# A change to a kernel

A Trainium2 kernel in Tile. Each change is traced through the code before it is run; then its result is given, and at the end why.

## The inputs

From the reference program:

~~~python
D_MODEL = 1024
BATCH = 1
SEQ = 256
DEPTH = 2
CTX_LEN = 256
GRID_W = 64
F32 = jnp.float32
NORM_EPS = 1e-6
N_BRANCH = 4
BRANCH_W = D_MODEL // N_BRANCH
A_HD = 64
A_HEADS = BRANCH_W // A_HD
A_W = A_HEADS * A_HD
A_DECAY_R = 32
A_AAA_R = 32
A_GATE_R = 64
A_GN_EPS = 64e-5
A_COLS = (A_W, A_W, A_W, A_DECAY_R, A_DECAY_R, A_AAA_R, A_AAA_R, A_GATE_R)
A_IN = sum(A_COLS)
B_DK = 64
B_DV = 64
B_HEADS = BRANCH_W // B_DV
B_QK = B_HEADS * B_DK
B_VW = B_HEADS * B_DV
B_CONV = 7
B_CHUNK = 64
B_COLS = (B_QK, B_QK, B_VW, B_HEADS, B_HEADS, B_HEADS, B_HEADS, B_VW)
B_IN = sum(B_COLS)
C_DV = 64
C_HEADS = BRANCH_W // C_DV
C_DK = C_DV // 2
C_QK = C_HEADS * C_DK
C_VW = C_HEADS * C_DV
C_GATE_R = 16
C_GATE_NORM = 16.0
C_CHUNK = 64
C_COLS = (C_QK, C_QK, C_VW, C_GATE_R, C_GATE_R, C_VW)
C_IN = sum(C_COLS)
D_HD = 64
D_HEADS = BRANCH_W // D_HD
D_KV_HEADS = 2
WINDOW = 128
BLOCK = 128
ROPE_BASE = 10000.0
D_COLS = (D_HEADS * D_HD, D_KV_HEADS * D_HD, D_KV_HEADS * D_HD)
~~~

The reference program's inputs, by name, type and shape:

~~~text
x: float32 [1, 256, 1024]
c: float32 [1, 1024]
ctx: float32 [1, 256, 1024]
c_ctx: float32 [1024]
ada_w: float32 [2, 1024, 6144]
ada_b: float32 [2, 6144]
norm_g: float32 [2, 4, 1024]
w_in: float32 [2, 1024, 7408]
gate_b: float32 [2, 4, 1024]
w_branch: float32 [2, 4, 256, 1024]
w_out: float32 [2, 1024, 1024]
rwkv_mu: float32 [2, 960]
rwkv_w0: float32 [2, 2, 256]
rwkv_w2: float32 [2, 2, 32, 256]
rwkv_a0: float32 [2, 2, 256]
rwkv_a2: float32 [2, 2, 32, 256]
rwkv_g2: float32 [2, 64, 256]
rwkv_kk: float32 [2, 256]
rwkv_ka: float32 [2, 256]
rwkv_rk: float32 [2, 4, 64]
rwkv_ln_g: float32 [2, 256]
rwkv_ln_b: float32 [2, 256]
gdn_conv: float32 [2, 7, 768]
gdn_a_log: float32 [2, 2, 4]
gdn_dt_bias: float32 [2, 2, 4]
gdn_norm_g: float32 [2, 64]
gla_gw2: float32 [2, 2, 16, 128]
gla_gb: float32 [2, 2, 128]
gla_norm_g: float32 [2, 64]
attn_sink: float32 [2, 4]
ffn_w1: float32 [2, 1024, 5632]
ffn_w2: float32 [2, 2816, 1024]
~~~

## The kernel

This version passes the check below. Parts that the changes do not touch are left out, as marked.

~~~python
import numpy as np
from contextlib import ExitStack, contextmanager
import concourse.bass as bass
import concourse.tile as tile
from concourse import mybir
F32 = mybir.dt.float32
F32R = mybir.dt.float32r
ACTF = mybir.ActivationFunctionType
ALU = mybir.AluOpType
AX = mybir.AxisListType
MARKS = None
PSUM = bass.MemoryType.PSUM
DRAM = bass.MemoryType.DRAM
D = 1024
WB = {"m": (2, 1, 1), "f": (2, 2, 2), "s": (6, 2, 0)}
T = 512
KD = 8
DEPTH = 2
FH = 2816
# ... lines 20 to 24 left out
R_CONV, R_NG0, R_NG2, R_GB, R_GLAB, R_GDNG, R_GLAG, R_DT, R_AL = 26, 68, 76, 84, 116, 118, 119, 120, 121
# ... lines 26 to 95 left out
def bc(ap, shape, axis):
    return ap.unsqueeze(axis).to_broadcast(shape)
class Kern:
    def __init__(self, tc, A, out, dbg=None):
        self.tc, self.nc, self.A, self.out, self.dbgd = tc, tc.nc, A, out, dbg or {}
        self.es = ExitStack()
        self.uid = 0
        self.last = None
    def nm(self, s="t"):
        self.uid += 1
        return f"{s}_{self.uid}"
# ... lines 107 to 109 left out
    def pool(self, name, bufs=1, space=None, es=None, side=None):
        kw = {} if space is None else {"space": space}
        if side:
            kw["side"] = side
        if space is None or space == PSUM:
            kw["reuse_waits"] = "tile"
        return (es or self.es).enter_context(self.tc.tile_pool(name=self.nm(name), bufs=bufs, **kw))
# ... lines 117 to 133 left out
    def act(self, out, in_, func, bias=0.0, scale=1.0, acc=None):
        kw = {} if acc is None else {"accum_out": acc}
        return self.nc.scalar.activation(out=out, in_=in_, func=func, bias=bias, scale=scale, **kw)
    def sig(self, out, in_, nbias=0.0, scale=1.0, shift=0.0):
        self.act(out, in_, ACTF.Exp, scale=-scale, bias=nbias)
        self.act(out, out, ACTF.Ln, bias=1.0)
        self.act(out, out, ACTF.Exp, scale=-1.0, bias=shift)
    def cp(self, out, in_, scale=1.0):
        return self.nc.scalar.activation(out=out, in_=in_, func=ACTF.Copy, scale=scale)
    def tt(self, out, a, b, op=ALU.mult, eng=None):
        return (eng or self.nc.vector).tensor_tensor(out=out, in0=a, in1=b, op=op)
    def ts(self, out, a, s1, s2=None, op0=ALU.mult, op1=None, eng=None):
        kw = {} if op1 is None else {"op1": op1}
        return (eng or self.nc.vector).tensor_scalar(out=out, in0=a, scalar1=s1, scalar2=s2, op0=op0, **kw)
    def stt(self, out, a, s, b, op0=ALU.mult, op1=ALU.mult):
        return self.nc.vector.scalar_tensor_tensor(out=out, in0=a, scalar=s, in1=b, op0=op0, op1=op1)
    def mm(self, out, lhsT, rhs, start=True, stop=True, skip=False):
        self.last = self.nc.tensor.matmul(out, lhsT=lhsT, rhs=rhs, start=start, stop=stop, skip_group_check=skip)
    def mmT(self, out, in_, idn):
# ... lines 153 to 162 stand in the diff
        for k in ("idn", "ones"):
            self.const(k, self.cst)
        self.zero = self.cst.tile([128, 128], F32R, name="zero")
        nc.gpsimd.memset(self.zero.bitcast(F32), 0.0)
        self.wp = self.pool("wp", 3)
        self.dram = self.pool("dram", 1, DRAM)
# ... lines 169 to 174 left out
    def load_params(self, l, pool, tmp):
# ... lines 176 to 179 left out
        def rows(r, src, n):
            dm(out=PR[r:r + n, :], in_=src.rearrange("(r p) -> r p", p=128))
# ... lines 182 to 202 left out
        P = pool.tile([128, 128], F32, name=self.nm("P"))
        nc.vector.tensor_copy(P, pt[:, 0:128])
        Q = pool.tile([128, 64], F32, name=self.nm("Q"))
# ... lines 206 to 210 left out
        self.P, self.Q = P, Q
    def shift_mix(self, ps, mi, out, q0, tmp, rows=128):
# ... lines 213 to 216 left out
        src = ps[0:rows, 0:n * 256].rearrange("p (s t) -> p s t", t=256)
# ... lines 218 to 224 left out
        self.act(out, in_, ACTF.Ln, bias=self.eps(eps, out), scale=scale)
        self.act(out, out, ACTF.Exp, scale=-0.5)
# ... lines 227 to 240 left out
    def tri_inverse(self, st, TT, tmp, step=lambda n=1: None):
# ... lines 242 to 294 left out
        for d in range(2):
            for p in range(2):
                r = p * 64 + 32 * d
                for b in range(2):
                    o = TT(d, b)[r:r + 32, :, q_of(1 - d)]
                    src = pw[r:r + 32, b * 8:b * 8 + 8, :]
# ... lines 301 to 304 left out
    def rwkv(self, l, getp, misc, y, full, other=lambda: None):
        nc, P, Q = self.nc, self.P, self.Q
        q0 = 0 if full else 256
        qs = 0 if full else 4
        c3 = lambda z: z.rearrange("p (n i) -> p n i", i=64)
        fl = lambda z: z.rearrange("p n i -> p (n i)")
        rws = [slice(0, 64), slice(64, 128)]
        with ExitStack() as es:
            main = self.pool("rw", 1, es=es)
            AR = main.tile([128, 2, 2, 8, 2, 64], F32, name=self.nm("AR"))
            XR = main.tile([128, 2, 2, 2, 8, 64], F32, name=self.nm("XR"))
# ... lines 316 to 337 left out
            for b in range(2):
# ... lines 339 to 356 left out
                for d in range(2):
# ... lines 358 to 372 left out
                    lo, hi = slice(0, 64), slice(1, 65)
# ... lines 374 to 388 left out
                    pr = c3(self.ps())
                    for p in range(2):
                        rw, ro = rws[p], rws[1 - p]
                        stn = lambda n: BK[rw, n, p:p + 2, :].rearrange("p m i -> p (m i)")
                        XL = tmp.tile([128, 8, 64], F32, tag="XL", name=self.nm("XL"), bufs=2)
                        for hf in range(2):
# ... lines 395 to 397 left out
                            for n4 in range(4):
                                n = hf * 4 + n4
                                self.mm(pp[:, n4, 0:mc], stn(n), AR[rw, d, b, n, 0:mc])
                            self.tt(XL[:, h4], pp[:, :, 0], bc(rmask[:, d, 0], [128, 4, 64], 1))
                            if mc == 2:
                                self.tt(XR[:, d, b, p, h4], pp[:, :, 1], bc(rmask[:, d, 1], [128, 4, 64], 1))
                        self.tri_put(st, d, b, p, XL[rw])
                        for n in range(8):
                            self.mm(pr[rw, n], XL[ro, n], Vo[ro, b, n])
                        pt = c3(self.ps())
                        for n in range(8):
                            self.mmT(pt[:, n], stn(n), self.c["idn"][rw, rw])
                        self.cp(BKt[:, d, b, p], pt)
                    self.cp(R0[:, d, b], pr)
                qq = slice(q0, T)
                self.tt(kds[0][:, qq], kds[0][:, qq], kds[1][:, qq], ALU.add, eng=nc.gpsimd)
                self.stt(kds[0][:, qq], kds[0][:, qq], P[:, R_RK + b:R_RK + b + 1], r[:, qq])
# ... lines 415 to 419 left out
            step = self.side(og)
            e2 = ExitStack()
            t2 = self.pool("rwi", 1, es=e2)
            self.mark("rtri%d" % l)
            self.tri_inverse(st, lambda d, b: TT[:, d, b], t2, step)
# ... lines 425 to 434 stand in the diff
                for d in range(2):
                    with HP():
                        n = ORD[d][s]
                        UV = ch.tile([128, 2, 2, 64], F32, tag=f"UV{d}", name=self.nm("UV"))
                        for p in range(2):
                            nc.gpsimd.tensor_copy(UV[rws[1 - p], :, p], Vo[rws[1 - p], :, n])
# ... lines 441 to 453 stand in the diff
                        nc.vector.tensor_copy(UV[0:64, :, 0], pu[0:64])
# ... lines 455 to 461 stand in the diff
                            ei = n if d == 0 else (7 if n == 0 else n - 1)
                            Zn = ch.tile([128, 2, 64], F32, tag=f"Z{d}", name=self.nm("Z"))
                            for b in range(2):
                                if s == 0:
                                    self.ts(Zn[:, b], pz[:, b], E[:, d, b, ei:ei + 1])
                                else:
                                    self.stt(Zn[:, b], pz[:, b], E[:, d, b, ei:ei + 1], ZE[d][:, b], ALU.mult, ALU.add)
                            Z[d] = Zn
                            if s < 6:
                                n2 = ORD[d][s + 1]
                                e2i = n2 if d == 0 else (7 if n2 == 0 else n2 - 1)
# ... lines 473 to 488 stand in the diff
            sg = o1.tile([64, 512], F32, name=self.nm("sg"))
# ... lines 490 to 497 stand in the diff
                self.act(sq[:, sl], pd[:, sl], ACTF.Square)
                pq = self.ps()
                self.mm(pq[:, sl], self.c["ones"], sq[:, sl])
                self.rsq(sq[:, sl], pq[:, sl], 1.0 / 64, GN_EPS)
                self.tt(ysb[:, sl], pd[:, sl], sq[:, sl])
                self.ts(ysb[:, sl], ysb[:, sl], P[:, R_LNG + b:R_LNG + b + 1], P[:, R_LNB + b:R_LNB + b + 1], ALU.mult, ALU.add)
                self.tt(ysb[:, sl], ysb[:, sl], bon[:, b, sl], ALU.add, eng=nc.gpsimd)
                pg = self.ps()
                self.mm(pg[:, sl], g2[:, 128 * b:128 * b + 128], sg[:, sl])
                self.tt(ysb[:, sl], pg[:, sl], ysb[:, sl])
                nc.sync.dma_start(out=y[:, b], in_=ysb[:, sl])
            e3.close()
            step(1000)
    def gdn(self, l, getp, misc, sg, y, full, other=lambda: None):
        nc, P, Q = self.nc, self.P, self.Q
        q0 = 0 if full else 256
        qs = 0 if full else 4
        with ExitStack() as es:
            main = self.pool("gd", 1, es=es)
# ... lines 517 to 528 left out
            qi = main.tile([128, 2, 2, 512], F32, name=self.nm("qi"))
            el = main.tile([128, 2, 2, 8], F32, name=self.nm("el"))
            st = self.tri_begin()
            At = main.tile([128, 2, 2, 8, 64], F32, name=self.nm("At"))
            TK = main.tile([128, 8, 8], F32, name=self.nm("TK"))
# ... lines 534 to 558 left out
            pc = self.ps()[:, 0:64].rearrange("p (m n c) -> p m n c", m=4, c=2)
# ... lines 560 to 567 left out
            def conv(nme, blk, out, qq):
# ... lines 569 to 573 left out
                src = ps[:, 0:n * 256].rearrange("p (s t) -> p s t", t=256)
# ... lines 575 to 583 left out
            def norm(b, w, qq):
                z = QK[:, b, w, qq:T]
                sq = tmp.tile([128, 512], F32, tag="sq", name=self.nm("sq"))
# ... lines 587 to 604 left out
            for b in range(2):
                for src, dst, sc in ((v2[:, b], Vt[:, b], 1.0), (QK[:, b, 0], kt[:, b], 1.0)):
                    pv = self.ps().rearrange("p (n e) -> p n e", e=64)
                    for n in range(8):
                        for p in range(2):
                            rw = slice(64 * p, 64 * p + 64)
                            self.mm(pv[rw, n], src[rw, 64 * n:64 * n + 64], self.c["idn"][rw, rw])
                    self.cp(dst, pv, scale=sc)
            for b in range(2):
                Dm = []
                for d in range(2):
                    pb = self.ps().rearrange("p (n i) -> p n i", i=64)
                    for n in range(8):
                        for p in range(2):
                            rw = slice(64 * p, 64 * p + 64)
# ... lines 620 to 633 left out
                for hf in range(2):
                    pr = self.ps().rearrange("p (n m i) -> p n m i", m=2, i=64)
                    mc = 2 if (full or hf) else 1
                    for n4 in range(4):
                        n = 4 * hf + n4
                        for p in range(2):
                            rw = slice(64 * p, 64 * p + 64)
                            tk = slice(64 * n, 64 * n + 64)
                            self.mm(pr[rw, n4, 0:mc], QK[rw, b, 0, tk], QK[rw, b, 0:mc, tk])
                    for d in range(2):
                        for n4 in range(4):
                            n = 4 * hf + n4
                            self.stt(Sm[:, d, n], pr[:, n4, 0], nB[:, n, 2 * d + b:2 * d + b + 1], Dm[d][:, n])
                        if mc == 2:
                            self.tt(At[:, d, b, 4 * hf:4 * hf + 4], pr[:, :, 1], Dm[d][:, 4 * hf:4 * hf + 4])
# ... lines 649 to 655 left out
            t2 = self.pool("gdi", 1, es=e2)
            self.mark("gtri%d" % l)
            TT = main.tile([128, 2, 2, 8, 64], F32, name=self.nm("TT"))
            nc.gpsimd.memset(TT.rearrange("p d b n i -> p (d b n i)"), 0.0)
            self.tri_inverse(st, lambda d, b: TT[:, d, b], t2, lambda: step(2))
            e2.close()
# ... lines 662 to 670 stand in the diff
                for d in range(2):
                    with HP():
                        n = ORD[d][s]
                        tk = slice(64 * n, 64 * n + 64)
                        So = St[d]
                        rws = [slice(0, 64), slice(64, 128)]
# ... lines 677 to 696 stand in the diff
                            Sn = ch.tile([128, 2, 64], F32, tag=f"S{d}", name=self.nm("S"))
                            for b in range(2):
                                if s == 0:
                                    nc.vector.tensor_copy(Sn[:, b], pz[:, b])
                                else:
                                    self.stt(Sn[:, b], So[:, b], el[:, d, b, n:n + 1], pz[:, b], ALU.mult, ALU.add)
                            St[d] = Sn
# ... lines 704 to 733 stand in the diff
        qs = 0 if full else 4
# ... lines 735 to 741 stand in the diff
            nc.gpsimd.memset(gw[64:96], 0.0)
            for d in range(2):
                nc.sync.dma_start(out=gw[64 + 16 * d:80 + 16 * d, 128 * d:128 * d + 128], in_=self.A["gla_gw2"][l, d])
            qf = main.tile([128, 2, 512], F32, name=self.nm("qf"))
            kf = main.tile([128, 2, 512], F32, name=self.nm("kf"))
            kft = main.tile([128, 2, 4, 128], F32, name=self.nm("kft"))
            E = main.tile([128, 2, 8], F32, name=self.nm("E"))
            AS = main.tile([128, 4, 4, 128], F32, name=self.nm("AS"))
            fl = lambda z: z.rearrange("p n i -> p (n i)")
            c3 = lambda z: z.rearrange("p (n i) -> p n i", i=64)
            for d in range(2):
                pz = self.ps()
                self.mm(pz, gw[64:96, 128 * d:128 * d + 128], misc[64:96])
                gb = P[:, R_GLAB + d:R_GLAB + d + 1]
                e = tmp.tile([128, 512], F32, tag="e", name=self.nm("e"))
                mn = tmp.tile([128, 512], F32, tag="mn", name=self.nm("mn"))
                self.act(e, pz, ACTF.Abs, bias=gb)
                self.ts(mn, pz, gb, 0.0, ALU.add, ALU.min)
                self.act(e, e, ACTF.Exp, scale=-1.0)
                self.act(e, e, ACTF.Ln, bias=1.0)
                D1 = tmp.tile([128, 8, 65], F32, tag="D1", name=self.nm("D1"))
                self.tt(D1[:, :, 1:65], c3(mn), c3(e), ALU.subtract)
                mid = 32 if d == 0 else 30
                nc.vector.tensor_reduce(out=D1[:, :, 0], in_=D1[:, :, 1:mid + 2], axis=AX.X, op=ALU.add, negate=True)
                Fc = tmp.tile([128, 8, 65], F32, tag="Fc", name=self.nm("Fc"))
                nc.vector.tensor_tensor_scan(out=fl(Fc), data0=smask, data1=fl(D1), initial=0.0, op0=ALU.mult, op1=ALU.add)
# ... lines 768 to 770 left out
                self.act(fl(EN), fl(Fc), ACTF.Exp, scale=-1.0 / 16)
                G = tmp.tile([128, 8], F32, tag="G", name=self.nm("G"))
                self.tt(G[:, 0:7], Fc[:, 0:7, 64], Fc[:, 1:8, 0], ALU.subtract)
                self.tt(G[:, 7:8], Fc[:, 7, 64:65], Fc[:, 0, 0:1], ALU.subtract)
                self.act(E[:, d], G, ACTF.Exp, scale=1.0 / 16)
                lo, hi = slice(0, 64), slice(1, 65)
                EI, EK = ((EP[:, :, hi], EN[:, :, hi]), (EN[:, :, lo], EP[:, :, lo]))[d]
                self.stt(c3(qf[:, d])[:, qs:8], c3(q)[:, qs:8], float(32 ** -0.5), EI[:, qs:8])
                self.tt(c3(kf[:, d]), c3(k), EK)
                pt = self.ps()
                for t4 in range(4):
                    self.mmT(pt[:, 128 * t4:128 * t4 + 128], kf[:, d, 128 * t4:128 * t4 + 128], self.c["idn"])
                self.cp(kft[:, d].rearrange("p t c -> p (t c)"), pt)
                yield
            t0 = q0 // 128
            for h in range(4):
                hw = slice(32 * h, 32 * h + 32)
                for d in range(2):
                    pa = self.ps().rearrange("p (t i) -> p t i", i=128)
                    for t4 in range(t0, 4):
                        tk = slice(128 * t4, 128 * t4 + 128)
                        self.mm(pa[:, t4], kf[hw, d, tk], qf[hw, d, tk])
                    m = bc(lmask[:, d], [128, 4 - t0, 128], 1)
                    if d == 0:
                        self.tt(AS[:, h, t0:4], pa[:, t0:4], m)
                    else:
                        a2 = tmp.tile([128, 4, 128], F32, tag="a2", name=self.nm("a2"))
# ... lines 798 to 812 stand in the diff
                    n = ORD[d][s]
# ... lines 814 to 820 stand in the diff
                        ei = n if d == 0 else (7 if n == 0 else n - 1)
                        Zn = tmp.tile([128, 64], F32, tag=f"Z{d}", name=self.nm("Z"), bufs=3)
                        if s == 0:
                            self.ts(Zn, pz[:, 0:64], E[:, d, ei:ei + 1])
                        else:
                            self.stt(Zn, pz[:, 0:64], E[:, d, ei:ei + 1], ZE[d], ALU.mult, ALU.add)
                        Z[d] = Zn
                        if s < 6:
                            n2 = ORD[d][s + 1]
                            e2i = n2 if d == 0 else (7 if n2 == 0 else n2 - 1)
# ... lines 831 to 845 stand in the diff
        with ExitStack() as es:
            main = self.pool("at", 1, es=es)
            tmp = self.pool("att", 2, es=es)
            qx, k, vt = yield from load(main, tmp)
            perm = self.const("perm", main)
            cos, sin = self.const("cos", main), self.const("sin", main)
            amask = self.const("amask", main).rearrange("p (d i) -> p d i", d=2)
            sink = main.tile([128, 4], F32, name=self.nm("sink"))
            nc.sync.dma_start(out=sink, in_=self.A["attn_sink"][l].partition_broadcast(128))
            lat = slice(256, 512)
            yy = main.tile([128, 2, 512], F32, name=self.nm("yy"))
            for z in (k[:, lat], qx[:, 0, lat], qx[:, 1, lat]):
                pr = self.ps()
                self.mm(pr[:, 0:256], perm, z)
                t1 = tmp.tile([128, 256], F32, tag="t1", name=self.nm("t1"))
                self.tt(t1, pr[:, 0:256], sin)
                self.tt(z, z, cos, eng=nc.gpsimd)
                self.tt(z, z, t1, ALU.add, eng=nc.gpsimd)
            yield
            sc = 64 ** -0.5
            units = [(h, t4, 256 if t4 < 2 else 512) for t4 in range(0 if full else 2, 4) for h in range(4)]
            for h, t4, nk in units:
                g, a = h // 2, h % 2
                rw = slice(64 * g, 64 * g + 64)
                pS = self.ps("S")
                self.mm(pS[:, 0:nk], qx[rw, a, 128 * t4:128 * t4 + 128], k[rw, 0:nk], stop=(nk == 256), skip=True)
                if nk == 512:
                    o = 384 if t4 == 2 else 256
                    self.mm(pS[:, o:o + 128], self.c["idn"], amask[:, t4 - 2], start=False, stop=True, skip=True)
                m = tmp.tile([128, 6], F32, tag="m", name=self.nm("m"))
                nc.vector.tensor_reduce(out=m[:, 0:1], in_=pS[:, 0:nk], axis=AX.X, op=ALU.max)
                self.ts(m[:, 1:2], m[:, 0:1], sc, sink[:, h:h + 1], ALU.mult, ALU.max)
                self.ts(m[:, 2:3], m[:, 1:2], -1.0)
                Pm = tmp.tile([128, 512], F32, tag="P", name=self.nm("P"))
                self.act(Pm[:, 0:nk], pS[:, 0:nk], ACTF.Exp, bias=m[:, 2:3], scale=sc, acc=m[:, 3:4])
                self.act(m[:, 4:5], sink[:, h:h + 1], ACTF.Exp, bias=m[:, 2:3])
                self.tt(m[:, 3:4], m[:, 3:4], m[:, 4:5], ALU.add)
                nc.vector.reciprocal(m[:, 5:6], m[:, 3:4])
                self.ts(Pm[:, 0:nk], Pm[:, 0:nk], m[:, 5:6])
# ... lines 885 to 888 left out
                self.cp(PT[:, 0:nk], pT[:, 0:nk])
                if h == 0:
                    po = self.ps("O")
                orw = slice(64 * a, 64 * a + 64)
                for j in range(nk // 128):
                    self.mm(po[orw, 128 * g:128 * g + 128], vt[:, j, 64 * g:64 * g + 64], PT[:, 128 * j:128 * j + 128],
                            start=(j == 0), stop=(j == nk // 128 - 1))
                if h == 3:
                    nc.vector.tensor_copy(yy[:, :, 128 * t4:128 * t4 + 128], po[:, 0:256].rearrange("p (g c) -> p g c", g=2))
                yield
            q0 = 0 if full else 256
            nc.sync.dma_start(out=y, in_=yy[:, :, q0:T])
            yield "hold"
    def wload(self, pieces, f):
        raw = self.wraw(pieces, f)
        hi, lo = self.wparts(f)
        self.split(hi, lo, raw)
        return hi, lo
    def wparts(self, f):
        wp = self.wps if f == "s" else self.wp
        return [wp.tile([128, 1024], F32R, tag=g + f, name=self.nm(g), bufs=WB[f][1]) for g in ("whi", "wlo")]
    def wraw(self, pieces, f):
        wp = self.wps if f == "s" else self.wp
        raw = wp.tile([128, 1024], F32, tag="raw" + f, name=self.nm("raw"), bufs=WB[f][0])
        for dst, src in pieces:
            self.nc.sync.dma_start(out=dst(raw), in_=src)
        return raw
    def psf(self, f):
        return self.psd.tile([128, 512], F32, tag="d" + f, name=self.nm("pd"), bufs=WB[f][2])
    def split(self, hi, lo, x):
        self.cp(hi, x)
        self.tt(lo, x, hi.bitcast(F32), ALU.subtract)
    def kcols(self, w, c0, n, o=0):
        return (lambda raw: raw.rearrange("p (k c) -> p k c", c=128)[:, :, o:o + n],
                w[:, c0:c0 + n].rearrange("(k p) c -> p k c", p=128))
    def dense_f(self, pieces, hh, hl, ts, f="m"):
        hi, lo = self.wload(pieces, f)
        n = ts.stop - ts.start
        pd = self.psf(f)
        h3, l3 = (z.rearrange("p (k c) -> p k c", c=128) for z in (hi, lo))
        for k in range(KD):
            self.mm(pd[:, 0:n], h3[:, k], hh[:, k, ts], start=(k == 0), stop=False)
            self.mm(pd[:, 0:n], h3[:, k], hl[:, k, ts], start=False, stop=False)
            self.mm(pd[:, 0:n], l3[:, k], hh[:, k, ts], start=False, stop=(k == KD - 1))
        return pd
    def dense_t(self, w, nk, c0, n, hh, hl, tiles, per, fs="m"):
        pds = {t: self.ps("t") for t in tiles}
        for kp in range(nk // per):
            f = fs[kp % len(fs)]
            src = w[kp * per * 128:(kp + 1) * per * 128, c0:c0 + n] if isinstance(c0, int) else None
            v = lambda z: z[:, 0:per * n].rearrange("p (k c) -> p k c", c=n)
            if src is not None:
                pieces = [(v, src.rearrange("(k p) c -> p k c", p=128))]
            else:
                pieces, o = [], 0
                for a, m in c0:
                    s = w[kp * per * 128:(kp + 1) * per * 128, a:a + m].rearrange("(k p) c -> p k c", p=128)
                    pieces.append((lambda z, o=o, m=m: v(z)[:, :, o:o + m], s))
                    o += m
            raw = self.wraw(pieces, f)
            hi, lo = self.wparts(f)
            self.split(hi[:, 0:per * n], lo[:, 0:per * n], raw[:, 0:per * n])
            for kk in range(per):
                k = kp * per + kk
                for t in tiles:
                    tk = slice(128 * t, 128 * t + 128)
                    a, z = k == 0, k == nk - 1
                    self.mm(pds[t][:, 0:n], hh[:, k, tk], v(hi)[:, kk], start=a, stop=False)
                    self.mm(pds[t][:, 0:n], hh[:, k, tk], v(lo)[:, kk], start=False, stop=False)
                    self.mm(pds[t][:, 0:n], hl[:, k, tk], v(hi)[:, kk], start=False, stop=z)
        return pds
    def cond(self):
        nc = self.nc
        with ExitStack() as es:
# ... lines 963 to 966 left out
            pc = self.ps()
            self.mmT(pc[:, 0:16], C, self.c["idn"][0:16, 0:16])
            th = t.tile([128, 16], F32, name="th")
            self.sig(th, pc[:, 0:16])
            self.tt(th, th, pc[:, 0:16])
# ... lines 972 to 974 left out
            t3 = th.rearrange("p (v k) -> p v k", v=2)
            self.cp(v[:, :, :, 0], t3)
            self.tt(v[:, :, :, 1], t3, v[:, :, :, 0].bitcast(F32), ALU.subtract)
    def ada_row(self, l, g, pool, f):
        pm = self.psf("f")
        v = lambda z: z.rearrange("p (k c) -> p k c", c=512)
        for kp in range(4):
            src = self.A["ada_w"][l][kp * 256:kp * 256 + 256, 512 * g:512 * g + 512].rearrange("(k p) c -> p k c", p=128)
            hi, lo = self.wload([(v, src)], f)
            for kk in range(2):
                k = kp * 2 + kk
                self.mm(pm, self.c4[:, k], v(hi)[:, kk], start=(k == 0), stop=False)
                self.mm(pm, self.c4[:, k], v(lo)[:, kk], start=False, stop=(k == KD - 1))
        t = pool.tile([128, 512], F32, tag="g", name=self.nm("g"))
        self.nc.vector.tensor_copy(t[0:4], pm[0:4])
        return t
    def ada_f(self, l, j0, mod, pool, f="f"):
        for g in range(4):
# ... lines 993 to 997 left out
            self.nc.vector.tensor_reduce(out=m, in_=pt.rearrange("p b (v w) -> p b v w", w=2), axis=AX.X, op=ALU.add)
            self.tt(m, m, bc(self.adab[:, j0 * 8 + 4 * g:j0 * 8 + 4 * g + 4], [128, 4, 2], 2), ALU.add)
# ... lines 1000 to 1010 left out
    def modcols(self, mod, ng, pool):
        Ac = pool.tile([128, 8, 2], F32, name=self.nm("Ac"))
        self.ts(Ac, mod[:, 8:16], 1.0, op0=ALU.add)
# ... lines 1014 to 1040 left out
    def gtiles(self, l, g, row, ngi, tiles, pool):
# ... lines 1042 to 1044 left out
        rw = pool.tile([5, 1024], F32, name=self.nm("rw"))
        self.nc.sync.dma_start(out=rw, in_=row[g])
        G = {}
        for v in ((0, 1) if tiles[0] < 2 else (0,)):
            G[v] = pool.tile([128, 1024], F32, name=self.nm("G"))
            for h in range(2):
                hs = slice(512 * h, 512 * h + 512)
                pg = self.psf("f")
# ... lines 1053 to 1055 left out
    def residual(self, l, w, nk, hh, hl, tiles, per, g, row, ngi, xt, side="left"):
        nc = self.nc
        with ExitStack() as es:
# ... lines 1059 to 1063 left out
            for h in range(2):
                pds = self.dense_t(w, nk, 512 * h, 512, hh, hl, tiles, per, "mf")
                for t in tiles:
                    junk = p2.tile([128, 512], F32, tag="jk", name=self.nm("jk"))
                    self.act(junk, pds[t], ACTF.Square, acc=ss[t][:, h:h + 1])
                    nc.vector.tensor_copy(yr[t][:, 512 * h:512 * h + 512], pds[t])
            for t in tiles:
                self.tt(ss[t][:, 0:1], ss[t][:, 0:1], ss[t][:, 1:2], ALU.add)
                self.rsq(ss[t][:, 0:1], ss[t][:, 0:1], 1.0 / D, EPS)
                self.stt(yr[t], yr[t], ss[t][:, 0:1], G[0 if t >= 2 else 1])
                self.tt(xt[:, t], xt[:, t], yr[t], ALU.add, eng=nc.gpsimd)
    def layer(self, l, xs, full, nxt):
        nc, A = self.nc, self.A
        w_in = A["w_in"][l]
        q0 = 0 if full else 256
        tiles = [0, 1, 2, 3] if full else [2, 3]
        qts, ats = slice(q0, T), slice(0, T)
        P, Q = self.P, self.Q
# ... lines 1082 to 1085 left out
        gd = self.dram.tile([8, 128, 4, T - q0], F32, name=self.nm("gd"))
        ym = ExitStack()
        yd = self.dram.tile([4, 128, 2, T - q0], F32, name=self.nm("yd"))
        gtp = self.pool("gt", 2, es=ym)
        hs = ExitStack()
        hp = self.pool("h1", 1, es=hs)
        hh = hp.tile([128, KD, 512], F32R, name=self.nm("hh"))
        hl = hp.tile([128, KD, 512], F32R, name=self.nm("hl"))
        self.norm_h(xs[1], [0, 1, 2, 3], Ac, Bc, hh, hl)
        xs[0].close()
        def col(c0, ts=ats, f="m"):
            return self.dense_f([self.kcols(w_in, c0, 128)], hh, hl, ts, f)
        off = {"r": (0, qts), "k": (256, ats), "v": (512, ats), "gq": (960, qts), "gk": (1216, ats), "gv": (1472, ats)}
        def getp(n):
            if n == "W":
                return col(768)
            c0, ts = off[n[:-1]]
            return col(c0 + 128 * int(n[-1]), ts)
        def silu2(c0, dst, tmp):
            for b in range(2):
                pg = col(c0 + 128 * b, qts)
                t = tmp.tile([128, 512], F32, tag="gt", name=self.nm("gt"), bufs=2)
                n = T - q0
                self.sig(t[:, 0:n], pg[:, 0:n])
                self.tt(dst[:, b, qts], t[:, 0:n], pg[:, 0:n])
# ... lines 1111 to 1113 left out
        pm = self.dense_f([self.kcols(w_in, 896, 64), self.kcols(w_in, 2512, 32, 64), self.kcols(w_in, 1728, 32, 96)], hh, hl, ats)
        with ExitStack() as e:
            self.shift_mix(pm, 7, misc, 0, self.pool("ms", 1, es=e), rows=64)
        self.cp(misc[64:128], pm[64:128])
        n = T - q0
        def load_attn(p, tmp):
            aq = p.tile([128, 2, 512], F32, name=self.nm("aq"))
            ak = p.tile([128, 512], F32, name=self.nm("ak"))
            vt = p.tile([128, 4, 128], F32, name=self.nm("vt"))
            self.cp(ak, col(3056))
            yield
            for a in range(2):
                pq = self.dense_f([self.kcols(w_in, 2800 + 64 * a, 64), self.kcols(w_in, 2928 + 64 * a, 64, 64)], hh, hl, qts)
                self.cp(aq[:, a, qts], pq[:, 0:n])
                yield
            vf = tmp.tile([128, 512], F32, tag="P", name=self.nm("vf"))
            self.cp(vf, col(3184))
            pv = self.ps()
            for t in range(4):
                self.mmT(pv[:, 128 * t:128 * t + 128], vf[:, 128 * t:128 * t + 128], self.c["idn"])
            self.cp(vt.rearrange("p t c -> p (t c)"), pv)
# ... lines 1135 to 1147 stand in the diff
                self.cp(vt[:, t], pv[t][:, 0:256])
# ... lines 1149 to 1155 stand in the diff
        with ExitStack() as e:
            p = self.pool("gin", 1, es=e)
            sg = p.tile([128, 2, 512], F32, name=self.nm("sg"))
            silu2(1744, sg, p)
            self.gdn(l, getp, misc, sg, yd[1], full, lambda: self.gla(l, load_gla, misc, yd[2], full))
        self.mark("gates%d" % l)
        mx.close()
        n = T - q0
        for fb in range(8):
            for i in range(4):
                pg = col(3312 + 1024 * i + 128 * fb, qts, "f")
                t = gtp.tile([128, 512], F32, tag="g", name=self.nm("g"))
                j = 32 + i * 8 + fb
                self.sig(t[:, 0:n], pg[:, 0:n], Q[:, j:j + 1])
                nc.sync.dma_start(out=gd[fb, :, i], in_=t[:, 0:n])
        self.mark("ada%d" % l)
        row = self.dram.tile([2, 5, 1024], F32, name=self.nm("row"))
        for g in range(2):
            nc.sync.dma_start(out=row[g, 4], in_=A["ada_b"][l, 2048 + 3072 * g:3072 + 3072 * g])
            self.ada_r(l, 2 + 3 * g, row[g], gtp)
# ... lines 1176 to 1189 left out
        with ExitStack() as e:
# ... lines 1191 to 1194 left out
            for i in range(4):
                y = p.tile([128, 2, T - q0], F32, tag="y", name=self.nm("y"))
# ... lines 1197 to 1200 left out
            for fb in range(8):
# ... lines 1202 to 1204 left out
                src = [(lambda z, i=i: v(z)[:, i], A["w_branch"][l, i, :, 128 * fb:128 * fb + 128].rearrange("(k p) c -> p k c", p=128))
                       for i in range(4)]
                hi, lo = self.wload(src, "mf"[fb % 2])
# ... lines 1208 to 1230 left out
        with ExitStack() as e:
            p = self.pool("h2", 1, es=e)
            hh = p.tile([128, KD, 512], F32R, name=self.nm("hh"))
            hl = p.tile([128, KD, 512], F32R, name=self.nm("hl"))
# ... lines 1235 to 1238 left out
            for j in range(22):
                pg = self.dense_f([self.kcols(w1, 128 * j, 128)], hh, hl, qts, "f")
# ... lines 1241 to 1243 left out
                pu = self.dense_f([self.kcols(w1, FH + 128 * j, 128)], hh, hl, qts, "mf"[j % 2])
# ... lines 1245 to 1259 left out
    def xload(self, l, es, tiles):
        xt = self.pool("x", 1, es=es, side="right").tile([128, 4, 1024], F32, name=self.nm("xt"))
        for t in tiles:
            if l == 0:
                src = (self.A["ctx"] if t < 2 else self.A["x"])[0, 128 * (t % 2):128 * (t % 2) + 128]
            else:
                src = self.xsave[t - 2]
# ... lines 1267 to 1309 left out
def kernel(**inputs):
# ... lines 1311 to 1316 left out
    for n, a in feeds.items():
        arrays[f"in_{n}_dram"] = a
        A[n] = nc.dram_tensor(f"in_{n}_dram", a.shape, mybir.dt.from_np(a.dtype), kind="ExternalInput").ap()
# ... lines 1320 to 1324 left out
~~~

## The check

Each version is built for the chip and then run in the instruction-level simulator with its race detector on. The run must end, and the outputs must be finite and agree with the reference within bounds. A version can fail by a data race, a semaphore race, a deadlock, NaN or inf, wrong values, a read of memory that it has not written, or a refusal by the build. The simulator fills memory that was never written with NaN and refuses most reads of bytes that still belong to an earlier tile. Tile gives a tile its slot at its first write; tiles of one tag take their slots in the order in which the code first writes them, while other ready work may be reordered; a deadlock over slots is found when the kernel is built. The race detector takes semaphore waits and drains, with what follows from them, as order. Queue order serves between TensorE's matmuls and transposes, except in the row-tile case below; on another engine it does not order a compute instruction's write after an earlier compute instruction's read, whatever the distance. It also counts as data races, when nothing orders them, two engines on one PSUM bank and 32-partition quadrant, reads included; two matmuls from different row tiles of one tiling mode into one bank and quadrant; and two Pool instructions in which different Q7 cores both read or both write the same 16 partitions, the cores being counted from each operand's start partition. A wait on an engine's compute instruction covers its earlier compute instructions. Most reads of SBUF or PSUM bytes last written under another tensor's name are refused, padding included.

## Change 1, to the kernel above

~~~diff
--- before.py
+++ after.py
@@ -153,10 +153,19 @@
         return self.nc.tensor.transpose(out, in_, idn)
     def ps(self, name="m"):
         return self.psm.tile([128, 512], F32, tag="m", name=self.nm(name))
+    def pc(self, i):
+        return self.psc[:, i].rearrange("p (b e) -> p b e", b=2)
+    def gather_out(self, Y, po, n, seen):
+        if n in seen:
+            self.tt(Y[:, :, n], Y[:, :, n], po, ALU.add)
+        else:
+            self.nc.vector.tensor_copy(Y[:, :, n], po)
+        seen.add(n)
     def setup(self):
         nc = self.nc
         self.psd = self.pool("psd", 1, PSUM)
-        self.psm = self.pool("psm", 5, PSUM)
+        self.psm = self.pool("psm", 4, PSUM)
+        self.psc = self.pool("psc", 1, PSUM).tile([128, 4, 128], F32, name="psc")
         self.cst = self.pool("cst")
         nc.scalar.preload_act_table_set("natural_log_exp_and_others")
         self.c = {}
@@ -425,10 +434,9 @@
             e2.close()
             self.mark("rchain%d" % l)
             e3 = ExitStack()
-            ch = self.pool("rwc", 3, es=e3)
-            Yp = [self.ps("Y") for _ in range(2)]
-            for b in range(2):
-                self.mm(Yp[b].rearrange("p (a c) -> p a c", a=4), self.zero, bc(self.zero, [128, 4, 128], 1), start=True, stop=False, skip=True)
+            ch = self.pool("rwc", 2, es=e3)
+            Y = ch.tile([128, 2, 8, 64], F32, name=self.nm("Y"), bufs=1)
+            seen = set()
             Z, ZE = [None, None], [None, None]
             HP = lambda: self.tc.high_priority(offset=20000)
             for s in range(8):
@@ -441,13 +449,13 @@
                         if s == 0:
                             R = R0[:, d, :, n, :]
                         else:
-                            pr = self.ps("R")[:, 0:128].rearrange("p (b e) -> p b e", b=2)
+                            pr = self.pc(d)
                             for b in range(2):
                                 for rw in rws:
                                     self.mm(pr[rw, b], AR[rw, d, b, n, 0], Z[d][rw, b])
                             R = ch.tile([128, 2, 64], F32, tag=f"R{d}", name=self.nm("R"))
                             self.tt(R, pr, R0[:, d, :, n, :], ALU.add)
-                        pu = self.ps("U")[:, 0:128].rearrange("p (b e) -> p b e", b=2)
+                        pu = self.pc(d)
                         for b in range(2):
                             for rw in rws:
                                 self.mm(pu[rw, b], TT[rw, d, b, n], R[rw, b])
@@ -455,7 +463,7 @@
                         self.cp(UV[64:128, :, 1], pu[64:128])
                         Zo = Z[d]
                         if s < 7:
-                            pz = self.ps("Z")[:, 0:128].rearrange("p (b e) -> p b e", b=2)
+                            pz = self.pc(d)
                             for b in range(2):
                                 for p in range(2):
                                     self.mm(pz[rws[p], b], BKt[:, d, b, p, n], UV[:, b, p])
@@ -473,16 +481,18 @@
                                 ZE[d] = ch.tile([128, 2, 64], F32, tag=f"ZE{d}", name=self.nm("ZE"))
                                 self.tt(ZE[d], Zn, bc(E[:, d, :, e2i], [128, 2, 64], 2), eng=nc.gpsimd)
                     if n >= qs:
+                        po = self.pc(2)
                         for b in range(2):
                             for p in range(2):
-                                o = Yp[b][rws[p], 64 * n:64 * n + 64]
-                                self.mm(o, UV[:, b, p], XR[:, d, b, p, n], start=False, stop=False, skip=True)
+                                o = po[rws[p], b]
+                                self.mm(o, UV[:, b, p], XR[:, d, b, p, n], stop=(s == 0), skip=True)
                                 if s:
-                                    self.mm(o, Zo[rws[p], b], AR[rws[p], d, b, n, 1], start=False, stop=False, skip=True)
+                                    self.mm(o, Zo[rws[p], b], AR[rws[p], d, b, n, 1], start=False, skip=True)
+                        self.gather_out(Y, po, n, seen)
                     step()
             self.mark("rout%d" % l)
             o1 = self.pool("rw3", 1, es=e3)
-            o = self.pool("rwo", 1, es=e3)
+            o = self.pool("rwo", 2, es=e3)
             g2 = o1.tile([64, 256], F32, name=self.nm("g2"))
             nc.sync.dma_start(out=g2, in_=self.A["rwkv_g2"][l])
             cent = self.const("cent", o1)
@@ -490,8 +500,7 @@
             sl = slice(q0, T)
             self.sig(sg[:, sl], misc[0:64, sl])
             for b in range(2):
-                ysb = o.tile([128, 512], F32, tag="ysb", name=self.nm("ysb"))
-                self.cp(ysb[:, sl], Yp[b][:, sl])
+                ysb = Y[:, b].rearrange("p n e -> p (n e)")
                 pd = self.ps()
                 self.mm(pd[:, sl], cent, ysb[:, sl])
                 sq = o.tile([128, 512], F32, tag="sq", name=self.nm("sq"))
@@ -662,9 +671,8 @@
             self.mark("gchain%d" % l)
             e3 = ExitStack()
             ch = self.pool("gdc", 2, es=e3)
-            Yp = [self.ps("Y") for _ in range(2)]
-            for b in range(2):
-                self.mm(Yp[b].rearrange("p (a c) -> p a c", a=4), self.zero, bc(self.zero, [128, 4, 128], 1), start=True, stop=False, skip=True)
+            Y = ch.tile([128, 2, 8, 64], F32, name=self.nm("Y"), bufs=1)
+            seen = set()
             St = [None, None]
             HP = lambda: self.tc.high_priority(offset=20000)
             for s in range(8):
@@ -677,20 +685,20 @@
                         if s == 0:
                             R = Vt[:, :, n, :]
                         else:
-                            pr = self.ps("R")[:, 0:128].rearrange("p (b e) -> p b e", b=2)
+                            pr = self.pc(d)
                             for b in range(2):
                                 for rw in rws:
                                     self.mm(pr[rw, b], ke[rw, d, b, tk], So[rw, b])
                             R = ch.tile([128, 2, 64], F32, tag=f"R{d}", name=self.nm("R"))
                             self.tt(R, Vt[:, :, n, :], pr, ALU.subtract)
-                        pu = self.ps("U")[:, 0:128].rearrange("p (b e) -> p b e", b=2)
+                        pu = self.pc(d)
                         for b in range(2):
                             for rw in rws:
                                 self.mm(pu[rw, b], TT[rw, d, b, n], R[rw, b])
                         if s < 7:
                             U2 = ch.tile([128, 2, 64], F32, tag=f"U2{d}", name=self.nm("U2"))
                             self.tt(U2, pu, bc(Wk[:, d, n], [128, 2, 64], 2))
-                            pz = self.ps("S")[:, 0:128].rearrange("p (b e) -> p b e", b=2)
+                            pz = self.pc(d)
                             for b in range(2):
                                 for rw in rws:
                                     self.mm(pz[rw, b], kt[rw, b, n], U2[rw, b])
@@ -704,30 +712,31 @@
                     if n >= qs:
                         U = ch.tile([128, 2, 64], F32, tag=f"U{d}", name=self.nm("U"))
                         self.tt(U, pu, bc(TK[:, n, 2 * d:2 * d + 2], [128, 2, 64], 2))
+                        po = self.pc(2)
                         for b in range(2):
                             for rw in rws:
-                                o = Yp[b][rw, tk]
+                                o = po[rw, b]
                                 if s:
-                                    self.mm(o, So[rw, b], qi[rw, d, b, tk], start=False, stop=False, skip=True)
-                                self.mm(o, U[rw, b], At[rw, d, b, n], start=False, stop=False, skip=True)
+                                    self.mm(o, So[rw, b], qi[rw, d, b, tk], stop=False, skip=True)
+                                self.mm(o, U[rw, b], At[rw, d, b, n], start=(s == 0), skip=True)
+                        self.gather_out(Y, po, n, seen)
                     step(2)
             self.mark("gout%d" % l)
             o = self.pool("gdo", 1, es=e3)
             for b in range(2):
-                self.rms_gate(Yp[b], y[:, b], sg[:, b], P[:, R_GDNG:R_GDNG + 1], q0, o)
+                self.rms_gate(Y[:, b].rearrange("p n e -> p (n e)"), y[:, b], sg[:, b], P[:, R_GDNG:R_GDNG + 1], q0, o, "sq")
             e3.close()
             step(1000)
-    def rms_gate(self, Yp, y, sg, g, q0, o, tags=("sq", "t")):
+    def rms_gate(self, Y, y, sg, g, q0, o, tag):
         sl = slice(q0, T)
-        sq = o.tile([128, 512], F32, tag=tags[0], name=self.nm("sq"))
-        self.act(sq[:, sl], Yp[:, sl], ACTF.Square)
+        sq = o.tile([128, 512], F32, tag=tag, name=self.nm("sq"))
+        self.act(sq[:, sl], Y[:, sl], ACTF.Square)
         pq = self.ps()
         self.mm(pq[:, sl], self.c["ones"], sq[:, sl])
         self.rsq(sq[:, sl], pq[:, sl], 1.0 / 64, EPS)
-        t = o.tile([128, 512], F32, tag=tags[1], name=self.nm("t"))
-        self.tt(t[:, sl], Yp[:, sl], sq[:, sl])
-        self.stt(t[:, sl], t[:, sl], g, sg[:, sl])
-        self.nc.sync.dma_start(out=y, in_=t[:, sl])
+        self.tt(sq[:, sl], Y[:, sl], sq[:, sl])
+        self.stt(Y[:, sl], sq[:, sl], g, sg[:, sl])
+        self.nc.sync.dma_start(out=y, in_=Y[:, sl])
     def gla(self, l, load, misc, y, full):
         nc, P, Q = self.nc, self.P, self.Q
         q0 = 0 if full else 256
@@ -735,7 +744,8 @@
         with ExitStack() as es:
             main = self.pool("gl", 1, es=es)
             tmp = self.pool("glt", 1, es=es)
-            q, k, vt, sg = yield from load(main, tmp)
+            qk, vt, sg = yield from load(main, tmp)
+            q, k = qk[:, 0], qk[:, 1]
             lmask = self.const("lmask", main).rearrange("p (d i) -> p d i", d=2)
             smask = self.const("smask", main)
             gw = main.tile([128, 256], F32, name=self.nm("gw"))
@@ -798,15 +808,15 @@
                         self.tt(a2[:, t0:4], pa[:, t0:4], m)
                         self.tt(AS[:, h, t0:4], AS[:, h, t0:4], a2[:, t0:4], ALU.add, eng=nc.gpsimd)
                     yield
-            Yp = [self.ps("Y") for _ in range(2)]
-            for b in range(2):
-                self.mm(Yp[b].rearrange("p (a c) -> p a c", a=4), self.zero, bc(self.zero, [128, 4, 128], 1), start=True, stop=False, skip=True)
-            for h in range(4):
-                b, p = h // 2, h % 2
+            Y = qk
+            for b in range(2):
+                py = self.ps()
                 for t4 in range(t0, 4):
                     tk = slice(128 * t4, 128 * t4 + 128)
-                    self.mm(Yp[b][64 * p:64 * p + 64, tk], vt[:, t4, 64 * h:64 * h + 64], AS[:, h, t4],
-                            start=False, stop=False, skip=True)
+                    for p in range(2):
+                        h = 2 * b + p
+                        self.mm(py[64 * p:64 * p + 64, tk], vt[:, t4, 64 * h:64 * h + 64], AS[:, h, t4])
+                self.cp(Y[:, b, q0:T], py[:, q0:T])
             Z, ZE = [None, None], [None, None]
             for s in range(8):
                 for d in range(2):
@@ -814,7 +824,7 @@
                     Zo = Z[d]
                     cr = slice(64 * (n % 2), 64 * (n % 2) + 64)
                     if s < 7:
-                        pz = self.ps("Z")
+                        pz = self.psc[:, 3]
                         for h in range(4):
                             self.mm(pz[32 * h:32 * h + 32, 0:64], kft[cr, d, n // 2, 32 * h:32 * h + 32],
                                     vt[cr, n // 2, 64 * h:64 * h + 64])
@@ -831,15 +841,17 @@
                             ZE[d] = tmp.tile([128, 64], F32, tag=f"ZE{d}", name=self.nm("ZE"), bufs=2)
                             self.ts(ZE[d], Zn, E[:, d, e2i:e2i + 1], eng=nc.gpsimd)
                     if s and n >= qs:
+                        po = self.pc(3)
                         for h in range(4):
                             b, p = h // 2, h % 2
                             hw = slice(32 * h, 32 * h + 32)
-                            self.mm(Yp[b][64 * p:64 * p + 64, 64 * n:64 * n + 64], Zo[hw], qf[hw, d, 64 * n:64 * n + 64],
-                                    start=False, stop=False, skip=True)
+                            self.mm(po[64 * p:64 * p + 64, b], Zo[hw], qf[hw, d, 64 * n:64 * n + 64])
+                        o = Y[:, :, 64 * n:64 * n + 64]
+                        self.tt(o, o, po, ALU.add)
                     yield
             for b in range(2):
                 yield
-                self.rms_gate(Yp[b], y[:, b], sg[:, b], P[:, R_GLAG:R_GLAG + 1], q0, tmp, ("e", "mn"))
+                self.rms_gate(Y[:, b], y[:, b], sg[:, b], P[:, R_GLAG:R_GLAG + 1], q0, tmp, ("e", "mn")[b])
             yield "hold"
     def attn(self, l, load, y, full):
         nc = self.nc
@@ -1135,13 +1147,12 @@
             yield
             return aq, ak, vt
         def load_gla(p, tmp):
-            lq = p.tile([128, 512], F32, name=self.nm("lq"))
-            lk = p.tile([128, 512], F32, name=self.nm("lk"))
+            qk = p.tile([128, 2, 512], F32, name=self.nm("lqk"))
             vt = p.tile([128, 4, 256], F32, name=self.nm("vt"))
             sg = p.tile([128, 2, 512], F32, name=self.nm("sg"))
-            self.cp(lk, col(2128))
+            self.cp(qk[:, 1], col(2128))
             yield
-            self.cp(lq[:, qts], col(2000, qts)[:, 0:n])
+            self.cp(qk[:, 0, qts], col(2000, qts)[:, 0:n])
             yield
             pv = self.dense_t(w_in, KD, 2256, 256, hh, hl, [0, 1, 2, 3], 4)
             for t in range(4):
@@ -1149,7 +1160,7 @@
             yield
             silu2(2544, sg, tmp)
             yield
-            return lq, lk, vt, sg
+            return qk, vt, sg
         self.mark("rwkv%d" % l)
         self.rwkv(l, getp, misc, yd[0], full, lambda: self.attn(l, load_attn, yd[3], full))
         self.mark("gdn%d" % l)
~~~

### Trace

1. Hunks in order.
- Setup: `psm` goes from 5 to 4 slots. New PSUM tile `psc` [128, 4, 128] F32; `pc(i)` views `psc[:, i]` as [128, 2, 64]. `gather_out` copies or adds PSUM into SBUF `Y`.
- rwkv: `rwc` goes from 3 to 2 bufs; `Yp` and its zeroing matmuls go; SBUF `Y` comes in. `pr`, `pu`, `pz` become `pc(d)`; the output goes to `pc(2)`, then `gather_out`. `rwo` gets 2 bufs; `ysb` becomes a view of `Y`.
- gdn: the same moves, with `pr`, `pu`, `pz` on `pc(d)` and `po` on `pc(2)`.
- `rms_gate`: one scratch tag; the result is written into `Y`.
- gla: `q`, `k` become halves of `qk`; `Y = qk`; `py` from `ps()`; `pz = psc[:, 3]`; `po = pc(3)`.
- `load_gla`: one tile `lqk` replaces `lq` and `lk`.

2. PSUM space. `psd` holds tag `dm` (1 slot) and `df` (2 slots) by `WB`, 3 banks. Before: 3 + 5 = 8. After: 3 + 4 + `psc`. `psc` is 4 × 128 × 4 B = 2048 B, exactly one bank, so the total is again 8. All four slices therefore share one bank. `dense_t` holds four `ps("t")` tiles at once for tiles 0 to 3, which equals the 4 slots; the chains no longer hold two `Yp` slots for their whole length, so the count fits.

3. Engines against each other in that bank. Tile serializes any two different engines on one bank within a tensor, and `psc` is one tensor, so `tensor_copy(UV[0:64, :, 0], pu[0:64])`, `cp(UV[64:128, :, 1], pu[64:128])` and the matmuls get semaphores. Two TensorE instructions get queue order alone.

4. rwkv `pu` at s = 0, d = 0. For b = 0: `mm(pu[0:64, 0], TT[0:64..], R[0:64, 0])` uses rows 0–63 and writes quadrants 0–1; the second uses rows 64–127 and writes quadrants 2–3. For b = 1 the same pairing repeats. Different row tiles always land in different quadrants within `pu`, and likewise within `pr`. Across d, rows 0–63 again write partitions 0–63. `pz` contracts over all 128 partitions of `BKt` and `UV`. No pair of row tiles meets in a quadrant here.

5. rwkv output group. At s = 0, `mm(o, UV, XR, stop=True)` has start=True and stands alone. At s ≥ 1 it is followed at once by `mm(o, Zo[rws[p], b], AR[...], start=False)`. Does another start=True clear the bits between them? The Trainium skill, "PSUM — Partial Sum Buffer", states that a first matmul clears the bits, not the data, for the whole bank on the quadrants it writes. In source order the pair is adjacent, and the b = 1 start comes after b = 0 has finished; data already written stays. d = 1's `pr` matmuls write `psc[:, 1]`, other bytes, at high priority, but on one bank of one tensor they get queue order (step 3), so the second matmul of the pair is not overtaken.

6. rwkv `Y`. `gather_out` copies on the first visit of n and adds on the second. The definition of `ORD` is left out. With `full` false only n ≥ 4 is written, and the later reads use `sl = slice(256, T)`, chunks 4 to 7. `self.tt(ysb[:, sl], pd[:, sl], sq[:, sl])` overwrites `Y` after `mm(pd, cent, ysb)` read it; both touch the same tile, so the write waits.

7. gdn: who writes `pc(d)` between `pu` and its last read? Take a trip with s < 7 and n ≥ qs, such as s = 0 of the full layer (qs = 0). `pu = self.pc(d)` is written, `self.tt(U2, pu, ...)` reads it, then `pz = self.pc(d)` writes the same bytes: `mm(pz[rw, b], kt[rw, b, n], U2[rw, b])`, both b, both halves, all of [128, 2, 64]. After that comes `self.tt(U, pu, bc(TK[...]))`. Before the change `pu` and `pz` were separate slots. Now `pu` names the bytes that hold `pz`, and Tile orders this read after the `pz` writes. `U` becomes `pz · TK`, not `pu · TK`. Only s = 7 escapes, having no `pz`. This is finite, ordered and wrong on every schedule. In rwkv both reads of `pu` come before `pz`, so the fault is confined to gdn.

8. gla `Y = qk`. `cp(Y[:, b, q0:T], py[:, q0:T])` overwrites q, then k. The printed readers of `q` and `k` are the `qf` and `kf` lines of the d loop, earlier in the source; the chain uses `qf`, `kft`, `vt`. Columns 0–255 of `qk[:, 0]` stay unwritten when `full` is false, and the reads cover `qs:8` and `sl` only. The `py` matmuls are single groups on disjoint columns or quadrants, each contracting over 128 partitions.

9. gla `po = pc(3)`. For h = 0..3, with b = h // 2, p = h % 2:
- h = 0: rows 0–31, partitions 0–63, columns of b = 0.
- h = 1: rows 32–63, partitions 64–127, b = 0.
- h = 2: rows 64–95, partitions 0–63, b = 1.
- h = 3: rows 96–127, partitions 64–127, b = 1.
Before, h = 0 and h = 2 went to `Yp[0]` and `Yp[1]`, two live tiles in two banks. Now both b columns are bytes 1536–2047 of the one `psc` bank. h = 0 and h = 2 are row tiles 0 and 64 of the same 32-row, 64-column mode, into quadrants 0–1 of one bank; h = 1 and h = 3 do the same in quadrants 2–3. The Trainium skill, "PSUM — Partial Sum Buffer", warns that two TensorE writes from different row tiles of one tiling mode into one bank and quadrant collide. Is there a wait between them? The four matmuls are consecutive on TensorE, write disjoint bytes, and wait only for `Zo`, `qf` and the earlier VectorE read of the bank, all met before h = 0. Tile gives them queue order alone. The check counts this as a data race, first at a trip with s ≥ 1 and n ≥ qs in layer 0.

10. gla `pz` across d. `cr` is rows 0–63 for even n and 64–127 for odd n, both writing all quadrants of `psc[:, 3]`. Between two trips `ts(Zn, pz...)` (at s = 0) or `stt(Zn, pz...)` (later) reads it on VectorE, and the next `pz` write waits for that read, so these are ordered. `po` overwrites `pz` only after `Zn` has read it.

11. `rms_gate`. `tt(sq, Y, sq)` and `stt(Y, sq, g, sg)` take SBUF operands from partition 0; the DMA now reads SBUF `Y`, a legal source. Tags "e" and "mn" keep their [128, 512] shape.

12. Weighing. The build fits in 8 banks. Two faults are certain: the gdn read of `pu` after `pz` (step 7), which shows only when outputs are compared at the end, and the row-tile pair in gla's `po` (step 9), which the race detector meets during layer 0. The race should be reported first; wrong values would be the outcome should the detector find those matmuls ordered.

Verdict before the run: it fails with a data race (chance of passing: 2 in 100).

### Result

The version failed with a data race.

~~~text
PsumBankConflict: PSUM bank conflict (core 0): PE WRITE(psc_64) and the earlier PE WRITE(psc_64) both use PSUM bank 7, partitions 0-31, and nothing orders them: the earlier instruction is PE instruction #2848 and engine PE is only synchronized with PE instructions through #2846. PSUM collision: two Tensor Engine matmuls from different row tiles (stationary operands at SBUF partitions 0 and 64, tiling mode 32x64) write the same PSUM bank quadrant (partitions 0-63 and 0-63) without ordering. The PE array runs different row tiles of one tiling mode concurrently; on trn2 this is NRT error 1004 (PSUM_COLLISION) at 4 or more fp32 columns per matmul and silently wrong sums at 1-2 columns.
Prior Instruction I-4181 :  PE Matmult wait:S[DVE_49]>=753 out=[dt.float32@psc_64_set+384:[[512, 64], [1, 64]]] in=[dt.float32@qf_638_3725_set+64:[[1024, 32], [1, 64]], dt.float32@Z_685_4131_set:[[64, 32], [1, 64]]] start_tensor_calc=True stop_tensor_calc=True tile_size=(32, 64) tile_position=(0, 0) 
Current Instruction I-4183 :  PE Matmult out=[dt.float32@psc_64_set+448:[[512, 64], [1, 64]]] in=[dt.float32@qf_638_3725_set+65600:[[1024, 32], [1, 64]], dt.float32@Z_685_4131_set+4096:[[64, 32], [1, 64]]] start_tensor_calc=True stop_tensor_calc=True tile_size=(32, 64) tile_position=(64, 0) 
~~~

## Trying a fix

Step 9 found it: I-4181 is h = 0, tile_position (0, 0), `psc` offset 384; I-4183 is h = 2, (64, 0), offset 448, both mode 32x64. A repair must put a cross-engine wait between them. Step 7's `U` read after gdn's `pz` is mended too.

~~~diff
--- before.py
+++ after.py
@@ -696,4 +696,7 @@
                             for rw in rws:
                                 self.mm(pu[rw, b], TT[rw, d, b, n], R[rw, b])
+                        if n >= qs:
+                            U = ch.tile([128, 2, 64], F32, tag=f"U{d}", name=self.nm("U"))
+                            self.tt(U, pu, bc(TK[:, n, 2 * d:2 * d + 2], [128, 2, 64], 2))
                         if s < 7:
                             U2 = ch.tile([128, 2, 64], F32, tag=f"U2{d}", name=self.nm("U2"))
@@ -711,6 +714,4 @@
                             St[d] = Sn
                     if n >= qs:
-                        U = ch.tile([128, 2, 64], F32, tag=f"U{d}", name=self.nm("U"))
-                        self.tt(U, pu, bc(TK[:, n, 2 * d:2 * d + 2], [128, 2, 64], 2))
                         po = self.pc(2)
                         for b in range(2):
@@ -847,6 +848,7 @@
                             hw = slice(32 * h, 32 * h + 32)
                             self.mm(po[64 * p:64 * p + 64, b], Zo[hw], qf[hw, d, 64 * n:64 * n + 64])
-                        o = Y[:, :, 64 * n:64 * n + 64]
-                        self.tt(o, o, po, ALU.add)
+                            if p:
+                                o = Y[:, b, 64 * n:64 * n + 64]
+                                self.tt(o, o, po[:, b], ALU.add)
                     yield
             for b in range(2):
~~~

VectorE's add of b = 0 now waits for h = 1, which covers h = 0, and h = 2 waits for that add because both touch the bank of `psc`. In gdn, `U` takes `pu` before `pz` overwrites it. No tile or bank is added. A start in another slice between the two matmuls of an output pair (step 5) would give wrong values. Queue order by source within the bank of `psc` rules that out. Chance of passing: 80 in 100.

The patched version passed the check.

The run confirms that the patched version ends without a race and with outputs within bounds; it was not run on a chip. The patch cures the fault: a VectorE add now stands between the two row tiles. The sentence of the try that a repair must put a cross-engine wait between them was too strict: outputs in separate banks would also satisfy the rule. It gives up one add over both b and any overlap of b = 1's matmuls with b = 0's. The move of `U` was not run alone, so its effect by itself is unproven.

## Why change 1 failed

The rule is that of the message and of the Trainium skill, "PSUM — Partial Sum Buffer": different row tiles of one tiling mode must not write one bank and quadrant unordered. Before the change `Yp[0]` and `Yp[1]`, two live tiles in two banks, kept the heads apart. A chip would be harmed: each matmul writes 64 fp32 columns, and the page reports error 1004 from 4 columns up.

The trace in hindsight. Step 9 decided it, and its bytes 1536–2047 hold both outputs of the message. The overwrite of step 7 stands by the code; the patched version moves `self.tt(U, pu, ...)` above `pz`. The cleared bits that step 5 asks about did not show as wrong values in the patched version, which leaves rwkv's `po` in `psc`; queue order within the bank keeps each pair together. Steps 2, 6 and 8 rested partly on left-out lines: other PSUM tags, `ORD`, and unprinted readers of `q` and `k`. The build accepted the bank count of step 2.

To carry over. When separate PSUM tiles are packed as column slices of one bank, list for each group of matmuls the stationary operand's start partition and the output quadrants; two different row tiles of one mode on the same quadrant need separate banks, or a wait or an explicit drain between them. Also check that each old name for the shared bytes is read before the next write to them.
